# A change to a kernel

A Trainium2 kernel in raw Bass. Each change is traced through the code before it is run; then its result is given, and at the end why.

## The inputs

From the reference program:

~~~python
D_MODEL = 1024
BATCH = 1
SEQ = 1024
DEPTH = 1
HEAD_DIM = 64
BLOCK = 128
A_Q_HEADS = 6
A_KV_HEADS = 2
WINDOW = 128
A_WIDTH = A_Q_HEADS * HEAD_DIM
A_KV_WIDTH = A_KV_HEADS * HEAD_DIM
B_HEADS = 4
B_WIDTH = B_HEADS * HEAD_DIM
DECAY_RANK = 64
ICLR_RANK = 64
GATE_RANK = 128
GN_EPS = 64e-5
C_HEADS = 6
C_WIDTH = C_HEADS * HEAD_DIM
MIX_WIDTH = A_WIDTH + B_WIDTH + C_WIDTH
A_COLS = A_WIDTH + 2 * A_KV_WIDTH
B_COLS = 3 * B_WIDTH + DECAY_RANK + ICLR_RANK + GATE_RANK
C_COLS = 3 * C_WIDTH
IN_COLS = A_COLS + B_COLS + C_COLS
NUM_BUCKETS = 32
MAX_EXACT = NUM_BUCKETS // 2
MAX_DISTANCE = 128
N_EXPERTS = 16
N_GROUPS = 4
EXPERTS_PER_GROUP = N_EXPERTS // N_GROUPS
TOP_K = 2
D_FF_EXPERT = 256
LN_EPS = 1e-5
ALPHA = (2 * DEPTH) ** 0.25
BETA_INIT = (8 * DEPTH) ** -0.25
kernel_name = "hybrid_swa_rwkv7_stickbreak_grouped_moe"
_drawn_inputs = setup_inputs
def setup_inputs(seed: int = 0) -> dict:
    key = jax.random.key(seed)
    ks = iter(jax.random.split(key, 40))
    f32 = jnp.float32
    L = DEPTH
    nrm = lambda shape, s: jax.random.normal(next(ks), shape, f32) * s
    uni = lambda shape, lo, hi: jax.random.uniform(next(ks), shape, f32, lo, hi)
    return {
        "x": nrm((BATCH, SEQ, D_MODEL), 1.0),
        "ln0_g": 1.0 + nrm((D_MODEL,), 0.02),
        "ln0_b": nrm((D_MODEL,), 0.02),
        "w_in": nrm((L, D_MODEL, IN_COLS), D_MODEL ** -0.5),
        "w_out": nrm((L, MIX_WIDTH, D_MODEL), MIX_WIDTH ** -0.5 * BETA_INIT),
        "sinks": nrm((L, A_Q_HEADS), 0.5),
        "rel_bias": nrm((NUM_BUCKETS, A_Q_HEADS), 0.5),
        "shift_mu": uni((L, B_COLS), 0.0, 1.0),
        "decay_w0": uni((L, B_WIDTH), -6.0, -1.0),
        "decay_up": nrm((L, DECAY_RANK, B_WIDTH), 0.5 * DECAY_RANK ** -0.5),
        "iclr_a0": nrm((L, B_WIDTH), 0.1),
        "iclr_up": nrm((L, ICLR_RANK, B_WIDTH), ICLR_RANK ** -0.5),
        "gate_up": nrm((L, GATE_RANK, B_WIDTH), GATE_RANK ** -0.5),
        "k_k": 0.85 + nrm((L, B_WIDTH), 0.05),
        "k_a": 1.0 + nrm((L, B_WIDTH), 0.05),
        "r_k": nrm((L, B_HEADS, HEAD_DIM), 0.1),
        "lnx_g": 1.0 + nrm((L, B_WIDTH), 0.02),
        "lnx_b": nrm((L, B_WIDTH), 0.02),
        "ln1_g": 1.0 + nrm((L, D_MODEL), 0.02),
        "ln1_b": nrm((L, D_MODEL), 0.02),
        "router_w": nrm((D_MODEL, N_EXPERTS), D_MODEL ** -0.5),
        "router_bias": nrm((N_EXPERTS,), 0.01),
        "w_gate": nrm((L, N_EXPERTS, D_MODEL, D_FF_EXPERT), D_MODEL ** -0.5),
        "w_up": nrm((L, N_EXPERTS, D_MODEL, D_FF_EXPERT), D_MODEL ** -0.5),
        "w_down": nrm((L, N_EXPERTS, D_FF_EXPERT, D_MODEL), D_FF_EXPERT ** -0.5 * BETA_INIT),
        "ln2_g": 1.0 + nrm((L, D_MODEL), 0.02),
        "ln2_b": nrm((L, D_MODEL), 0.02),
    }
def setup_inputs(seed=0):
    import zlib
    import numpy as np
    out = dict(_drawn_inputs(seed))
    spreads = {}
    factors = {'sinks': 8.0,
     'decay_up': 3.05,
     'iclr_a0': 2.899,
     'lnx_g': 4.725,
     'lnx_b': 4.782,
     'ln2_g': 2.802,
     'ln2_b': 2.803}
    for name, (base, spread) in spreads.items():
        noise = np.random.default_rng([zlib.crc32(name.encode()), seed]).standard_normal(out[name].shape)
        drawn = base * np.exp(spread * noise) if base else spread * noise
        out[name] = __import__('jax').numpy.asarray(drawn.astype(out[name].dtype))
    for name, factor in factors.items():
        out[name] = (out[name] * factor).astype(out[name].dtype)
    return out
~~~

## The kernel

This version passes the check below. Parts that the changes do not touch are left out, as marked.

~~~python
from contextlib import ExitStack
import numpy as np
import concourse.bass as bass
from concourse import mybir
F32 = mybir.dt.float32
I32 = mybir.dt.int32
F32R = mybir.dt.float32r
U32 = mybir.dt.uint32
ALU = mybir.AluOpType
ACT = mybir.ActivationFunctionType
AX = mybir.AxisListType.X
P = 128
T = 1024
D = 1024
NT, ND = T // P, D // P
HALF = 512
HD = 64
# ... lines 18 to 24 left out
N_B = 8
N_CM = 18
K_TILES = (3, 4, 5, 9)
N_BUCKETS, MAX_EXACT, MAX_DISTANCE, WINDOW = 32, 16, 128, 128
N_TOEPLITZ = 384
NEG = -1e30
CLAMP = 30.0
PC = {}
# ... lines 33 to 54 left out
def bias_constants():
    dist = 255 - np.arange(N_TOEPLITZ)
# ... lines 57 to 61 left out
    hot = (np.arange(N_BUCKETS)[:, None] == bucket[None, :]) & inside[None, :]
    outside = np.broadcast_to(np.where(inside, 0.0, NEG), (N_BUCKETS, N_TOEPLITZ))
    return np.concatenate([hot, outside], axis=1)
CONST = {}
# ... lines 66 to 77 left out
N_LEVELS = 5
class Memory:
    def __init__(self, nc, start, end=229344):
        self.nc, self.at, self.end = nc, start, end
    def put(self, name, shape, dtype=F32):
        t = self.nc.alloc_sbuf_tensor_at(name, shape, dtype, offset=self.at)
        size = 4 * int(np.prod(shape[1:]))
        self.at += -(-size // 32) * 32
        assert self.at <= self.end, (name, self.at)
        return t
def bcast(ap, *dims):
    return bass.AP(ap.tensor, ap.offset, [list(ap.ap[0])] + [list(d) for d in dims])
def normalise_input(nc, ctx, x, ln_rows, w_cm, C, params, x_sb, hT, H, mem):
    sem = lambda n: ctx.enter_context(nc.semaphore(n))
# ... lines 92 to 101 left out
    const_sb, const_d, par_sb, par_d, mask_sb, mask_d = params
    with ExitStack() as inner:
        bank = [inner.enter_context(nc.psum_tensor(f"xT{d}", [P, HALF], F32)) for d in range(ND)]
        with nc.Block() as block:
            @block.sync
            def _(sp):
                for i in range(NT):
                    sp.dma_start(x_sb[:, i, :], x[i * P:(i + 1) * P, :]).then_inc(x_in[i], 16)
                for t in range(2):
                    sp.dma_start(H["w_ring"][:, t, :], w_cm[t]).then_inc(w_in[t], 16)
            @block.scalar
            def _(act):
                act.dma_start(const_sb[:], const_d).then_inc(const_in, 16)
                act.dma_start(par_sb[:], par_d).then_inc(const_in, 16)
                act.dma_start(mask_sb[:], mask_d).then_inc(const_in, 16)
                for k in range(2):
                    act.dma_start(gb[:, k, :], ln_rows[k:k + 1, :].to_broadcast([P, D])).then_inc(rows_in, 16)
                act.wait_ge(const_in, 48)
                for half in range(2):
                    i0 = 4 * half
                    act.wait_ge(aggr, i0 + 4)
                    act.activation(std[:, i0:i0 + 4], mv[:, i0:i0 + 4, 1], ACT.Sqrt, bias=LN_EPS).then_inc(std_done, 1)
                    for d in range(ND):
                        act.wait_ge(xT_done, half * ND + d + 1)
                        act.activation(hT[:, d, half * HALF:(half + 1) * HALF], bank[d][:], ACT.Identity,
                                       bias=C("ln0_b", d), scale=C("ln0_g", d)).then_inc(hT_done, 1)
            @block.vector
            def _(dve):
                for half in range(2):
                    for i in range(4 * half, 4 * half + 4):
                        dve.wait_ge(x_in[i], 16)
                        for k in range(2):
                            dve.bn_stats(stats[:, i, 6 * k:6 * k + 6],
                                         x_sb[:, i, k * HALF:(k + 1) * HALF]).then_inc(stat, 1)
                        dve.wait_ge(stat, 2 * i + 2)
                        dve.bn_aggr(mv[:, i, :], stats[:, i, :]).then_inc(aggr, 1)
                    dve.wait_ge(std_done, half + 1)
                    dve.reciprocal(rstd[:, 4 * half:4 * half + 4], std[:, 4 * half:4 * half + 4]).then_inc(rstd_done, 1)
                    dve.wait_ge(rstd_done, half + 1)
                    for i in range(4 * half, 4 * half + 4):
                        dve.tensor_scalar(x_sb[:, i, :], x_sb[:, i, :], mv[:, i, 0:1], rstd[:, i:i + 1],
                                          ALU.subtract, ALU.mult).then_inc(xn_done, 1)
            @block.tensor
            def _(pe):
                pe.wait_ge(const_in, 48)
                for half in range(2):
                    pe.wait_ge(xn_done, 4 * half + 4)
                    for d in range(ND):
                        if half:
                            pe.wait_ge(hT_done, d + 1)
                        for j in range(4):
                            mm = pe.transpose(bank[d][:, j * P:(j + 1) * P],
                                              x_sb[:, 4 * half + j, d * P:(d + 1) * P], C("ident"))
                        mm.then_inc(xT_done, 1)
PREP = ["scan", "kk", "kk2", "norm0", "norm1", "kfac", "knew", "rk", "recip", "kkn", "bonus0", "bonus1",
        "at", "rt", "ba", "bt", "kt", "pt", "bh", "kh"]
def prep_at(g, name):
    return 1 + g * len(PREP) + PREP.index(name) + 1
def project(nc, ctx, w_cm, w_v, up_d, gate_d, qk_dram, h_dram, C, hT, pm, v_tok, R, H, mem):
    sem = lambda n: ctx.enter_context(nc.semaphore(n))
# ... lines 162 to 192 left out
    with ExitStack() as inner:
        pb = [inner.enter_context(nc.psum_tensor(f"proj{b}", [P, HALF], F32)) for b in range(6)]
        sb = [inner.enter_context(nc.psum_tensor(f"small{b}", [P, HALF], F32)) for b in range(2)]
        with nc.Block() as block:
            @block.sync
            def _(sp):
                sp.dma_start(up_sb[:], up_d).then_inc(up_in, 16)
                sp.dma_start(gate_sb[:], gate_d).then_inc(up_in, 16)
                def store(u):
                    sp.wait_ge(proj_out, 2 * (N_B + u + 1))
                    sp.dma_start(qk_dram[u], stage[:, u % 2, :]).then_inc(stored[u % 2], 16)
# ... lines 204 to 223 left out
            def _(pool):
                pool.wait_ge(H["rows_in"], 32)
                for i in range(NT):
                    pool.wait_ge(H["xn_done"], i + 1)
                    if i >= 2:
                        pool.wait_ge(h_out[i % 2], 16 * (i // 2))
                    pool.tensor_tensor(hb[:, i % 2, :], x_sb[:, i, :], gb[:, 0, :], ALU.mult).then_inc(h_mul, 1)
                    pool.wait_ge(h_mul, i + 1)
                    pool.tensor_tensor(hb[:, i % 2, :], hb[:, i % 2, :], gb[:, 1, :], ALU.add).then_inc(h_done, 1)
            @block.tensor
            def _(pe):
# ... lines 235 to 260 left out
                for g in range(2):
                    cols = slice(g * P, (g + 1) * P)
                    for half in range(2):
                        hs = slice(half * HALF, (half + 1) * HALF)
                        for lhsT, rhs in ((up_sb[0:64, cols], pm[0:64, XWXA, hs]),
                                          (up_sb[64:128, cols], pm[64:128, XWXA, hs]),
                                          (gate_sb[:, cols], pm[:, XG, hs])):
# ... lines 268 to 289 left out
            def _(act):
# ... lines 291 to 318 left out
                for t in range(N_B):
                    copy_out(t)
                    if t == 2:
                        act.wait_ge(mixed, 2)
                        act.activation(pm[0:64, XWXA, :], pm[0:64, XWXA, :], ACT.Tanh).then_inc(squashed, 1)
                        act.activation(pm[:, XG, :], pm[:, XG, :], ACT.Sigmoid).then_inc(squashed, 1)
# ... lines 325 to 337 left out
                for i in range(NT):
                    act.wait_ge(v_done, i + 1)
                    act.copy(v_tok[:, i, :], pb[4 + i % 2][:]).then_inc(v_out, 1)
# ... lines 341 to 348 left out
            def _(dve):
# ... lines 350 to 356 left out
                for t in range(N_B):
# ... lines 358 to 361 left out
                    dve.scalar_tensor_tensor(pm[:, t, :], diff[:], C("mu", t), praw[:, 1:T + 1],
# ... lines 363 to 365 left out
                for g in range(2):
                    r, k, v = (pm[:, (R0, K0, V0)[j] if g == 0 else (R1, K1, V1)[j], :] for j in range(3))
# ... lines 368 to 404 left out
                    dve.tensor_tensor(k, k, Pinv[:, 0:T], ALU.mult).then_inc(prep, 1)
                    dve.tensor_copy(PT[:, g, :], Pe[:, :, CH]).then_inc(prep, 1)
                    dve.wait_ge(v_done, NT)
                    after("pt")
                    dve.tensor_tensor(per_chunk(bh[:, g, :]), per_chunk(bt[:, g, :]), at_PT, ALU.mult).then_inc(prep, 1)
                    dve.tensor_tensor(per_chunk(kh[:, g, :]), per_chunk(k), at_PT, ALU.mult).then_inc(prep, 1)
TURNS = [x for level in range(1, N_LEVELS + 1) for x in (f"T{level}", f"Y{level}", f"X{level}")][:-1]
MADE = ["turn", "A0", "A1", "A2", "A3", "AV", "X0", *TURNS, "GU", "RT", "MT"]
KEPT_ACT = ["a_tok", "bh_tok", "X0", *[x for x in TURNS if x[0] != "Y"], "GU"]
KEPT_DVE = ["kh_tok", "v_tok", "A0", "A1", "A2", "A3", "level0", "XT0", "AV",
# ... lines 415 to 421 stand in the diff
    bh_tok = R["bh_tok"]
    kh_tok = R["kh_tok"]
    v_tok = mem.put("vb_tok", [P, NT, 256])
    Am = mem.put("chunk_products", [P, 2, 4, 512])
    XT = mem.put("inverse_T", [P, 2, 4, P])
    X = mem.put("inverse", [P, 2, 4, P])
    Tm = mem.put("inverse_step", [P, 2, 4, P])
    GU = mem.put("gu", [P, 2, 2, 4, HD])
    RT, S = R["RT"], R["S"]
    MT = mem.put("state_map", [P, 2, 4, P])
    made = [sem("made0"), sem("made1")]
    kept_act = [sem("kept_act0"), sem("kept_act1")]
    kept_dve = [sem("kept_dve0"), sem("kept_dve1")]
    z_done, s_done, y_done, y_out = sem("z_done"), sem("s_done"), sem("y_done"), sem("y_out")
    def cols4(ap):
        return ap.rearrange("p (h t) -> p h t", h=4)
    def part(st, hh, kind, ar):
        at = kind * 256 + ar * P
        return Am[:, st, hh, at:at + P]
    with ExitStack() as inner:
# ... lines 442 to 447 stand in the diff
                    n = i // 2
                    B = bank[3 * st:3 * st + 3]
                    act_has = lambda x: pe.wait_ge(kept_act[st], upto(KEPT_ACT, n, x))
                    dve_has = lambda x: pe.wait_ge(kept_dve[st], upto(KEPT_DVE, n, x))
                    ts = slice(i * P, (i + 1) * P)
                    if name == "turn":
                        if n:
                            pe.wait_ge(kept_dve[st], n * len(KEPT_DVE))
                        for g in range(2):
                            pe.transpose(B[0][:, g * P:(g + 1) * P], AR[:, g, i, 0, :], C("ident"))
                            pe.transpose(B[0][:, (2 + g) * P:(3 + g) * P], bh[:, g, ts], C("ident"))
                            pe.transpose(B[1][:, g * P:(g + 1) * P], kh[:, g, ts], C("ident"))
                            mm = pe.transpose(B[1][:, (2 + g) * P:(3 + g) * P], pm[:, (V0, V1)[g], ts], C("ident"))
                    elif name[0] == "A" and name != "AV":
# ... lines 462 to 465 left out
                        elif hh == 1:
                            dve_has("v_tok")
# ... lines 468 to 471 left out
                        pe.matmul(dst[:, 0:256], pm[e * HD:(e + 1) * HD, (K0, K1)[g], ts], ar, start=True, stop=True)
                        mm = pe.matmul(dst[:, 256:512], bt[e * HD:(e + 1) * HD, g, ts], ar, start=True, stop=True)
                    elif name == "AV":
                        dve_has("A3")
                        for hh in range(4):
                            mm = pe.matmul(B[1][:, hh * HD:(hh + 1) * HD], part(st, hh, 0, 0),
                                           v_tok[:, i, hh * HD:(hh + 1) * HD], start=True, stop=True)
# ... lines 479 to 512 left out
                def outputs_and_state(st, i):
# ... lines 514 to 517 left out
                    for g in range(2):
                        for e in range(2):
# ... lines 520 to 523 left out
                            mm = pe.matmul(dst, v_tok[:, i, hh * HD:(hh + 1) * HD], part(st, hh, 0, 1),
                                           start=False, stop=i == 0, skip_group_check=True)
                    pe.wait_ge(kept_dve[st], upto(KEPT_DVE, n, "MT3"))
                    for cc in range(2):
# ... lines 528 to 539 left out
                        for g in range(2):
# ... lines 541 to 543 left out
                            mm = pe.matmul(dst, kh_tok[rows, i, g * P:(g + 1) * P], v_tok[rows, i, g * P:(g + 1) * P],
# ... lines 545 to 556 left out
            def _(act):
# ... lines 558 to 573 left out
                for i in range(0, NT, 2):
# ... lines 575 to 577 left out
                    for st in range(2):
                        act.wait_ge(y_done, i + st + 1)
                        cols = slice((i + st) * P, (i + st + 1) * P)
                        for g in range(2):
                            ins = act.copy(mixT[:, 3 + g, cols], ybank[:, g * P:(g + 1) * P])
                        ins.then_inc(y_out, 1)
            @block.vector
            def _(dve):
                def step(name, st, i):
# ... lines 587 to 594 left out
                    elif name == "v_tok":
                        dve.tensor_copy(v_tok[:, i, :], B[1][:, 256:512]).then_inc(done, 1)
# ... lines 597 to 614 left out
                    elif name[0] == "Y":
                        was_made(name)
                        level = int(name[1]) - 1
                        dve.copy_predicated(XT[:, st, :, :], bcast(masks[:, level * P:(level + 1) * P], [0, 4], [1, P]),
# ... lines 619 to 626 left out
                        cc, g = q // 2, q % 2
                        dve.scalar_tensor_tensor(MT[:, st, q, :], C("ident"), PT[:, g, 2 * i + cc:2 * i + cc + 1],
                                                 B[cc][:, g * P:(g + 1) * P], ALU.mult, ALU.add).then_inc(done, 1)
                for i in range(0, NT, 2):
                    for name in KEPT_DVE:
                        for st in range(2):
                            step(name, st, i + st)
                    for c in range(2 * i, min(2 * i + 4, NCH - 1)):
                        dve.wait_ge(z_done, c + 1)
                        dve.tensor_tensor(S[:, (c + 1) % 2, :, :], zbank[:, 0:256].rearrange("p (g v) -> p g v", g=2),
# ... lines 637 to 643 stand in the diff
    ring = 4
    ex = upper.put("exp_z", [P, ring, HALF])
    sp = mem.put("softplus", [P, ring, HALF])
    w = mem.put("weights", [P, ring, HALF])
    acc = mem.put("later_softplus", [P, 3, HALF])
    late_end = mem.at
    zeros = mem.put("zeros", [P, P])
    qa = mem.put("window_qk", [P, 4, T])
    rel = mem.put("rel_bias", [32, 8])
    hot = mem.put("bucket_one_hot", [32, 2, N_TOEPLITZ])
    toep = mem.put("toeplitz_rows", [8, N_TOEPLITZ])
    bias = mem.put("bias", [P, 6, 256])
    sink = mem.put("sink", [P, 8])
    late = Memory(nc, start, late_end)
    L = late.put("logits", [P, 2, 6, 256])
    Pr = late.put("probs", [P, 2, 6, 256])
    PrT = late.put("probs_T", [P, 2, 12, P])
    st = late.put("softmax_stats", [P, 2, 6, 8])
# ... lines 662 to 668 stand in the diff
    RAW, MASKED = -1, 0
    sp_at = lambda u, step: 2 * (u + 1) + step
    acc_done, s_done, w_raw, w_done, av_done, o_out = (sem(f"sb_{n}") for n in ("acc", "s", "w_raw", "w", "av", "o"))
    zero_done, toep_made, toep_kept, toep_out, bias_in = (sem(n) for n in ("zero_done", "toep_made", "toep_kept", "toep_out", "bias_in"))
    l_made, l_kept, stat, stat2, p_done, p_norm, pT_made, pT_kept, o_made, o_kept = (
        sem(f"win_{n}") for n in ("l_made", "l_kept", "stat", "stat2", "p", "p_norm", "pT_made", "pT_kept", "o_made", "o_kept"))
    groups = [(h, qg) for h in range(6) for qg in range(2)]
    diag = [kb >= 4 * qg for _, qg, kb in UNITS]
    first = [kb == 4 * qg + 3 for _, qg, kb in UNITS]
    last = [kb == 0 for _, _, kb in UNITS]
# ... lines 679 to 685 left out
    def norm_part(v):
        g, half = v // 2, v % 2
        hs = slice(half * HALF, (half + 1) * HALF)
        return g, hs, mixT[:, 3 + g, hs]
    NZ = 5
    with ExitStack() as inner:
        gb = inner.enter_context(nc.psum_tensor("norm_bank", [P, HALF], F32))
        zb = [inner.enter_context(nc.psum_tensor(f"z{b}", [P, HALF], F32)) for b in range(NZ)]
        ob = [inner.enter_context(nc.psum_tensor(f"o{b}", [P, HALF], F32)) for b in range(2)]
        tb = zb[NZ - 1]
# ... lines 696 to 710 stand in the diff
                        sp_.wait_ge(toep_kept, 1)
                        sp_.dma_start(toep_dram, toep[0:6, :].unsqueeze(1).to_broadcast([6, P, N_TOEPLITZ])).then_inc(toep_out, 16)
# ... lines 713 to 722 stand in the diff
                    pe.wait_ge(qk_in[t % 2], 32 * (t // 2 + 1))
                    if u >= NZ:
                        pe.wait_ge(w_raw, u - NZ + 1)
                    elif u == NZ - 1:
                        pe.wait_ge(toep_kept, 1)
                    pe.matmul(zb[u % NZ][:, c0[u]:], qk[rows, t % 2, 1, kb * P:(kb + 1) * P],
                              qk[rows, t % 2, 0, qg * HALF + c0[u]:(qg + 1) * HALF],
                              start=True, stop=True).then_inc(z_done, 1)
                def suffix(u):
                    pe.wait_ge(sp_step, sp_at(u, MASKED))
# ... lines 733 to 740 left out
                def values(u):
# ... lines 742 to 745 left out
                        pe.wait_ge(o_out, g - 1)
                    rows = slice((h % 2) * HD, (h % 2 + 1) * HD)
                    pe.matmul(ob[g % 2][rows, c0[u]:], v_tok[:, kb, h * HD:(h + 1) * HD], w[:, u % ring, c0[u]:],
                              start=first[u], stop=last[u], skip_group_check=True).then_inc(av_done, 1)
                def norm(lag, v):
                    if lag == 0:
                        pe.matmul(gb[:], C("head_mean"), norm_part(v)[2], start=True, stop=True).then_inc(mean_done, 1)
                    elif lag == 2:
                        pe.wait_ge(squared, v + 1)
                        pe.wait_ge(centred, v + 1)
# ... lines 756 to 761 stand in the diff
                    if u + 2 < N:
                        scores(u + 2)
                    if u and u - 1 < N:
                        suffix(u - 1)
                    if u >= 2:
                        values(u - 2)
            @block.scalar
            def _(act):
                def weights(u):
                    act.wait_ge(s_done, u + 1)
# ... lines 772 to 790 left out
                        norm(*norm_at[u])
                    if u < N:
                        act.wait_ge(z_done, u + 1)
                        if u >= ring:
                            act.wait_ge(sp_step, sp_at(u - ring, RAW))
                        b = ex[:, u % ring, c0[u]:]
                        act.activation(b, zb[u % NZ][:, c0[u]:], ACT.Exp).then_inc(e_done, 1)
                        act.wait_ge(e_done, u + 1)
                        act.activation(b, b, ACT.Ln, bias=1.0).then_inc(l_done, 1)
                    if u >= 2:
                        weights(u - 2)
# ... lines 802 to 811 stand in the diff
                        if v:
                            dve.wait_ge(gn_done, v)
                        dve.tensor_tensor(yc[:], norm_part(v)[2], gb[:], ALU.subtract).then_inc(centred, 1)
                    if u < N:
                        dve.wait_ge(l_done, u + 1)
                        if u >= ring:
                            dve.wait_ge(s_done, u - ring + 1)
                            dve.wait_ge(acc_done, 2 * adds[u - ring])
                        d = slice(c0[u], c0[u] + P)
                        dve.scalar_tensor_tensor(sp[:, u % ring, c0[u]:], ex[:, u % ring, c0[u]:], CLAMP,
                                                 zb[u % NZ][:, c0[u]:], ALU.min, ALU.max).then_inc(sp_step, 1)
# ... lines 823 to 829 left out
                    if u >= 2:
                        v = u - 2
                        dve.wait_ge(w_raw, v + 1)
                        if diag[v]:
                            dve.copy_predicated(w[:, v % ring, c0[v]:c0[v] + P], masks[:, N_LEVELS * P:(N_LEVELS + 1) * P],
# ... lines 835 to 837 left out
                        if last[v]:
# ... lines 839 to 842 left out
                            dve.tensor_copy(mixT[rows, 5 + h // 2, qg * HALF:(qg + 1) * HALF], ob[g % 2][rows, :]
# ... lines 844 to 874 left out
    with ExitStack() as inner:
        lb = inner.enter_context(nc.psum_tensor("logit_banks", [P, 4 * HALF], F32))
        pTb = inner.enter_context(nc.psum_tensor("prob_banks", [P, 3 * HALF], F32))
        ob = inner.enter_context(nc.psum_tensor("out_bank", [P, HALF], F32))
        blocks = lambda n: (1,) if n == 0 else (0, 1)
        keys = [slice(P, 256) if n == 0 else slice(0, 256) for n in range(NT)]
        with nc.Block() as block:
            @block.tensor
            def _(pe):
                pe.wait_ge(qa_in, 64)
                def logits(n):
# ... lines 886 to 888 left out
                    for e in range(2):
                        rows = slice(e * HD, (e + 1) * HD)
                        for j in range(3):
                            at = e * 2 * HALF + j * 256
                            mm = pe.matmul(lb[:, at + lo:at + 256], qa[rows, j, n * P:(n + 1) * P],
# ... lines 894 to 904 left out
                def outputs(n):
# ... lines 906 to 908 left out
                    for h in range(6):
                        e, j = h // 3, h % 3
                        for kb in blocks(n):
                            mm = pe.matmul(ob[e * HD:(e + 1) * HD, j * P:(j + 1) * P],
                                           v_tok[:, n - 1 + kb, 384 + e * HD:384 + (e + 1) * HD], PrT[:, n % 2, 2 * h + kb, :],
# ... lines 914 to 925 left out
            def _(act):
                def exponentials(n):
                    b = n % 2
                    act.wait_ge(stat, 4 * (n + 1))
                    if n >= 2:
                        act.wait_ge(pT_made, n - 1)
                    for h in range(6):
                        act.activation(Pr[:, b, h, keys[n]], L[:, b, h, keys[n]], ACT.Exp, bias=st[:, b, 1, h:h + 1],
                                       accum_out=st[:, b, 2, h:h + 1])
                    act.activation(st[:, b, 3, 0:6], st[:, b, 3, 0:6], ACT.Exp).then_inc(p_done, 1)
                exponentials(0)
                for n in range(NT):
                    if n + 1 < NT:
                        exponentials(n + 1)
                    act.wait_ge(pT_made, n + 1)
                    if n >= 2:
                        act.wait_ge(o_made, n - 1)
                    if n == 0:
                        act.copy(PrT[:, 0, :, :].rearrange("p (h k) q -> p h k q", k=2)[:, :, 1, :],
                                 pTb[:].rearrange("p (h k q) -> p h k q", h=6, k=2)[:, :, 1, :]).then_inc(pT_kept, 1)
                    else:
                        act.copy(PrT[:, n % 2, :, :].rearrange("p a q -> p (a q)"), pTb[:]).then_inc(pT_kept, 1)
            @block.vector
            def _(dve):
# ... lines 950 to 977 left out
                dve.wait_ge(rel_in, 48)
                logits(0)
                for n in range(NT + 1):
# ... lines 981 to 984 left out
                    if n:
                        dve.wait_ge(o_made, n)
                        dve.tensor_copy(mixT[:, 0:3, (n - 1) * P:n * P],
                                        ob[:, 0:3 * P].rearrange("p (j q) -> p j q", j=3)).then_inc(o_kept, 1)
N_EXPERTS, N_GROUPS, PER_GROUP, TOP_K, FF = 16, 4, 4, 2, 256
MAX_BLOCKS = TOP_K * T // P + N_EXPERTS - 1 + 1
MIN_BLOCKS = TOP_K * T // P
PLAN_ENDS = MAX_BLOCKS + 1
PLAN = PLAN_ENDS + N_EXPERTS
EXPERTS_AT = 108672
W_COLS = 2 * ND * FF + 2 * D
N_WBUF = 3
SPARE_ROW = TOP_K * T
SLOT_BLOCKS = MAX_BLOCKS + 1
# ... lines 999 to 1014 left out
def mix_and_route(nc, ctx, wgu_d, wd_d, h_dram, h1_dram, rows4, rw_d, rb_d, route_d, C, mixT, w_out, w_out_in, K, mem):
    sem = lambda n: ctx.enter_context(nc.semaphore(n))
    h1, rows, gates, slots, plan = K["h1"], K["rows"], K["gates"], K["slots"], K["plan"]
    hb_at = mem.at
    hb = mem.put("h_in", [P, 2, D])
    r_at = mem.at
    r = mem.put("residual", [P, 2, D])
# ... lines 1022 to 1032 left out
    at_place = nc.alloc_sbuf_tensor_at("at_place", [P, TOP_K * NT, P], F32, offset=hb_at)
    in_block = nc.alloc_sbuf_tensor_at("in_block", [P, TOP_K * NT, SLOT_BLOCKS], F32, offset=r_at)
    block_ids = nc.alloc_sbuf_tensor_at("block_ids", [P, TOP_K * NT, SLOT_BLOCKS, 2], F32,
                                        offset=r_at + 4 * TOP_K * NT * SLOT_BLOCKS)
# ... lines 1037 to 1054 left out
    with ExitStack() as inner:
        mb = [inner.enter_context(nc.psum_tensor(f"m{b}", [P, HALF], F32)) for b in range(4)]
        xb = [inner.enter_context(nc.psum_tensor(f"rx{b}", [P, HALF], F32)) for b in range(2)]
        rbk = inner.enter_context(nc.psum_tensor("router_bank", [P, HALF], F32))
        cb = inner.enter_context(nc.psum_tensor("count_bank", [P, HALF], F32))
        with nc.Block() as block:
            @block.sync
            def _(sp):
                for k in range(4):
                    sp.dma_start(rows[:, k, :], rows4[k:k + 1, :].to_broadcast([P, D])).then_inc(par_in, 16)
                sp.dma_start(rw[:].rearrange("p k e -> p (k e)"), rw_d).then_inc(par_in, 16)
                sp.dma_start(rb[:], rb_d.to_broadcast([P, 16])).then_inc(par_in, 16)
                sp.dma_start(rc[:], route_d.to_broadcast([P, N_ROUTE])).then_inc(par_in, 16)
                for i in range(NT):
                    if i >= 2:
                        sp.wait_ge(resid, 2 * (i - 1))
                    sp.dma_start(hb[:, i % 2, :], h_dram[i * P:(i + 1) * P, :]).then_inc(h_in[i % 2], 16)
                    if i >= 2:
                        sp.wait_ge(h1_done, i - 1)
                        sp.dma_start(h1_dram[(i - 2) * P:(i - 1) * P, :], h1[:, i - 2, :]).then_inc(h1_out, 16)
                for i in range(NT - 2, NT):
                    sp.wait_ge(h1_done, i + 1)
                    sp.dma_start(h1_dram[i * P:(i + 1) * P, :], h1[:, i, :]).then_inc(h1_out, 16)
                for e in range(2):
                    load_expert(sp, e, K, wgu_d, wd_d)
                sp.wait_ge(h1_out, 16 * NT)
            @block.tensor
            def _(pe):
                def mix(i, between=None):
                    for half in range(2):
# ... lines 1085 to 1089 left out
                        for k in range(ND):
                            mm = pe.matmul(mb[n % 4][:], mixT[:, k, i * P:(i + 1) * P],
                                           w_out[:, k, half * HALF:(half + 1) * HALF], start=k == 0, stop=k == ND - 1)
# ... lines 1093 to 1105 left out
                pe.wait_ge(w_out_in, 16)
# ... lines 1107 to 1125 left out
            def _(act):
                for i in range(NT):
                    act.wait_ge(ln_aggr, i + 1)
                    act.activation(std[:, i, 0:1], mv[:, i, 1:2], ACT.Sqrt, bias=LN_EPS).then_inc(ln_std, 1)
                    act.wait_ge(xT_made, i + 1)
                    if i:
                        act.wait_ge(r_made, i)
                    for d in range(ND):
                        act.activation(xT[:, d, :], xb[d // 4][:, (d % 4) * P:(d % 4 + 1) * P], ACT.Identity,
                                       bias=C("ln1_b", d), scale=C("ln1_g", d)).then_inc(xT_kept, 1)
                act.wait_ge(r_made, NT)
                act.activation(score[:].rearrange("p i e -> p (i e)"), rbk[:, 0:P], ACT.Sigmoid).then_inc(scored, 1)
            @block.gpsimd
            def _(pool):
                for k in range(TOP_K):
                    pool.iota(ids[:, k, :, 0], pattern=[[P, NT]], base=0, channel_multiplier=1).then_inc(ids_done, 1)
                    pool.iota(ids[:, k, :, 1], pattern=[[P, NT]], base=k * T - SPARE_ROW, channel_multiplier=1).then_inc(ids_done, 1)
                pool.wait_ge(par_in, 16 * 7)
                for i in range(NT):
                    pool.wait_ge(xn, i + 1)
                    pool.tensor_tensor(h1[:, i, :], r[:, i % 2, :], rows[:, 0, :], ALU.mult).then_inc(h1_mul, 1)
                    pool.wait_ge(h1_mul, i + 1)
                    pool.tensor_tensor(h1[:, i, :], h1[:, i, :], rows[:, 1, :], ALU.add).then_inc(h1_done, 1)
# ... lines 1149 to 1321 left out
def load_expert(eng, e, K, wgu_d, wd_d):
# ... lines 1323 to 1325 left out
    eng.dma_start(K["experts"][:, w, n:n + 2 * D], wd_d[e, :, :]).then_inc(K["experts_in"][w], 16)
def experts(nc, ctx, h1_dram, y_dram, wgu_d, wd_d, out, C, K, mem):
    sem = lambda n: ctx.enter_context(nc.semaphore(n))
# ... lines 1329 to 1331 left out
    WD = W[:, :, 2 * ND * FF:2 * ND * FF + 2 * D].rearrange("p w (k f) -> p w k f", k=2)
# ... lines 1333 to 1337 left out
    xg = mem.put("slot_rows", [P, 2, D])
# ... lines 1339 to 1342 left out
    y = mem.put("slot_out", [P, 2, D])
# ... lines 1344 to 1355 left out
    with ExitStack() as inner:
        gub = inner.enter_context(nc.psum_tensor("gu_bank", [P, HALF], F32))
        xb = [inner.enter_context(nc.psum_tensor(f"xg_bank{b}", [P, HALF], F32)) for b in range(2)]
        ab = inner.enter_context(nc.psum_tensor("act_bank", [P, HALF], F32))
        yb = [inner.enter_context(nc.psum_tensor(f"y_bank{b}", [P, HALF], F32)) for b in range(4)]
        with nc.Block() as block:
            @block.sync
            def _(sp):
                load = lambda e: load_expert(sp, e, K, wgu_d, wd_d)
                def signal(e):
                    sp.wait_ge(w_in[weight_buffer(e)], 32 * (e // N_WBUF + 1))
                    sp.nop().then_inc(w_ready, 1)
                load(2)
                signal(0)
                for e in range(N_WBUF, N_EXPERTS):
                    signal(e - N_WBUF + 1)
                    at = PLAN_ENDS + e - N_WBUF
                    sp.wait_ge(stored, sp.value_load(plan[0:1, at:at + 1], min_val=0, max_val=MAX_BLOCKS) + 1)
                    load(e)
                for e in range(N_EXPERTS - N_WBUF + 1, N_EXPERTS):
                    signal(e)
# ... lines 1377 to 1550 left out
def combine(nc, ctx, y_dram, out, K, mem):
    sem = lambda n: ctx.enter_context(nc.semaphore(n))
    h1, rows, gates = K["h1"], K["rows"], K["gates"]
    R = 3
    yg = mem.put("y_rows", [P, R, TOP_K, D])
    f = mem.put("sum", [P, R, D])
    o = mem.put("normed", [P, R, D])
# ... lines 1558 to 1567 left out
        def _(sp):
            def load(i):
                if i >= R:
                    sp.wait_ge(y2_done, i - R + 1)
                for k in range(TOP_K):
                    sp.dma_start(yg[:, i % R, k, :], y_dram[k * T + i * P:k * T + (i + 1) * P, :]
                                 ).then_inc(y_in[i % R], 16)
            for i in range(R):
                load(i)
            for i in range(NT):
                if i + R < NT:
                    load(i + R)
                sp.wait_ge(bias_pool, i + 1)
                sp.wait_ge(bias_dve, i + 1)
                sp.dma_start(out[i * P:(i + 1) * P, :], o[:, i % R, :]).then_inc(o_out[i % R], 16)
            for b in range(R):
                sp.wait_ge(o_out[b], 16 * len(range(b, NT, R)))
        @block.scalar
        def _(act):
            def first(i):
                act.wait_ge(y_in[i % R], 32 * (i // R + 1))
                if i >= R:
                    act.wait_ge(xn, i - R + 1)
                act.activation(f[:, i % R, :], yg[:, i % R, 0, :], ACT.Copy, scale=gates[:, 0, i:i + 1]).then_inc(y1_done, 1)
            first(0)
            for i in range(NT):
                if i + 1 < NT:
                    first(i + 1)
                act.wait_ge(aggr, i + 1)
                act.activation(std[:, i, 0:1], mv[:, i, 1:2], ACT.Sqrt, bias=LN_EPS).then_inc(dev, 1)
                act.wait_ge(shift, i + 1)
                if i >= R:
                    act.wait_ge(o_out[i % R], 16 * (i // R))
                act.activation(o[:, i % R, :], f[:, i % R, :], ACT.Identity, bias=std[:, i, 2:3],
                               scale=std[:, i, 1:2]).then_inc(xn, 1)
        @block.gpsimd
        def _(pool):
            for i in range(NT):
                b = i % R
                pool.wait_ge(xn, i + 1)
                pool.tensor_tensor(o[:, b, :], o[:, b, :], rows[:, 2, :], ALU.mult).then_inc(gain, 1)
                pool.wait_ge(gain, i + 1)
                pool.tensor_tensor(o[:, b, HALF:], o[:, b, HALF:], rows[:, 3, HALF:], ALU.add).then_inc(bias_pool, 1)
        @block.vector
        def _(dve):
            def add_bias(i):
                dve.wait_ge(gain, i + 1)
                dve.tensor_tensor(o[:, i % R, 0:HALF], o[:, i % R, 0:HALF], rows[:, 3, 0:HALF], ALU.add).then_inc(bias_dve, 1)
            for i in range(NT):
                b = i % R
                dve.wait_ge(y1_done, i + 1)
                dve.scalar_tensor_tensor(f[:, b, :], yg[:, b, 1, :], gates[:, 1, i:i + 1], f[:, b, :],
                                         ALU.mult, ALU.add).then_inc(y2_done, 1)
                dve.wait_ge(y2_done, i + 1)
                dve.scalar_tensor_tensor(f[:, b, :], h1[:, i, :], ALPHA, f[:, b, :], ALU.mult, ALU.add).then_inc(f_done, 1)
                dve.wait_ge(f_done, i + 1)
                for k in range(2):
                    dve.bn_stats(stats[:, i, 6 * k:6 * k + 6], f[:, b, k * HALF:(k + 1) * HALF]).then_inc(stat, 1)
                dve.wait_ge(stat, 2 * i + 2)
                dve.bn_aggr(mv[:, i, :], stats[:, i, :]).then_inc(aggr, 1)
                if i >= 2:
                    add_bias(i - 2)
                dve.wait_ge(dev, i + 1)
                dve.reciprocal(std[:, i, 1:2], std[:, i, 0:1]).then_inc(inv, 1)
                dve.wait_ge(inv, i + 1)
                dve.scalar_tensor_tensor(std[:, i, 2:3], mv[:, i, 0:1], -1.0, std[:, i, 1:2],
                                         ALU.mult, ALU.mult).then_inc(shift, 1)
            add_bias(NT - 2)
            add_bias(NT - 1)
def hybrid_decoder(nc, d, out, dbg=None, stop=None):
    h_dram = nc.dram_tensor("h_scratch", [T, D], F32).ap()
    toep_dram = nc.dram_tensor("toeplitz_scratch", [6, P, N_TOEPLITZ], F32).ap()
    h1_dram = nc.dram_tensor("h1_scratch", [T, D], F32).ap()
    y_dram = nc.dram_tensor("y_scratch", [SPARE_ROW + 1, D], F32).ap()
    qk_dram = nc.dram_tensor("qk_scratch", [N_CM - N_B, P, T], F32).ap()
    with ExitStack() as ctx:
        keep = Memory(nc, 17408)
        const_sb = keep.put("const_sb", [P, N_CONST])
        par_sb = keep.put("par_sb", [P, N_PC])
        mask_sb = keep.put("mask_sb", [P, (N_LEVELS + 1) * P], I32)
        def C(name, k=0, n=None):
            if name in CONST:
                at, width = CONST[name]
                return const_sb[:, at:at + width]
            at = PC[name][0] + k
            return par_sb[:, at:at + (n or 1)]
        early = keep.at
        v_tok = keep.put("v_tok", [P, NT, HALF])
        spent = keep.at
        pm = keep.put("mixed_channels", [P, N_B, T])
        R = {"AR": keep.put("ar", [P, 2, NT, 2, P]), "bt": keep.put("bt", [P, 2, T])}
        wv_at = keep.at
        R["bh"], R["kh"] = keep.put("bh", [P, 2, T]), keep.put("kh", [P, 2, T])
        R["wv"] = nc.alloc_sbuf_tensor_at("wv_sb", [P, ND, HALF], F32, offset=wv_at)
        gate_at = keep.at
        R["g"], R["bonus"] = keep.put("gate", [P, 2, T]), keep.put("bonus", [P, 2, T])
        R["PT"] = keep.put("chunk_decay", [P, 2, NCH])
        zone = keep.at
        hT = keep.put("hT", [P, ND, T])
        mixT = nc.alloc_sbuf_tensor_at("mixT", [P, ND, T], F32, offset=zone)
        work = keep.at
        for name, tile in (("bh_tok", 0), ("kh_tok", 5)):
            R[name] = nc.alloc_sbuf_tensor_at(name, [P, NT, 256], F32, offset=zone + tile * 4 * T)
        R["RT"] = nc.alloc_sbuf_tensor_at("r_total", [P, 2, 2, P], F32, offset=zone + 2 * 4 * T)
# ... lines 1672 to 1677 stand in the diff
             "gb": nc.alloc_sbuf_tensor_at("ln0_rows", [P, 2, D], F32, offset=ar_at + 8 * D)}
        for name in ("xn_done", "rows_in"):
            H[name] = ctx.enter_context(nc.semaphore(name))
        H["w_in"] = [ctx.enter_context(nc.semaphore(f"w_in{b}")) for b in range(2)]
        after_ring = work + 8 * ND * P
        late = Memory(nc, early, zone)
        K = {"h1": late.put("h1", [P, NT, D]), "rows": late.put("ln_rows", [P, 4, D]),
             "gates": late.put("gates", [P, 2, NT]), "slots": late.put("slots", [P, 2, NT], I32),
             "plan": late.put("plan", [1, PLAN], I32), "ids": late.put("slot_ids", [P, SLOT_BLOCKS, 2], I32)}
        first = EXPERTS_AT
        step = (work + 4 * ND * D - first) // 8 * 4
        assert late.at < first and first + 4 * W_COLS <= zone and first + 2 * step + 4 * W_COLS <= 229344
        K["experts"] = bass.AP(nc.alloc_sbuf_tensor_at("expert_weights", [P, (2 * step) // 4 + W_COLS], F32, offset=first), 0,
                               [[(2 * step) // 4 + W_COLS, P], [step // 4, N_WBUF], [1, W_COLS]])
        K["experts_in"] = [ctx.enter_context(nc.semaphore(f"expert_in{b}")) for b in range(N_WBUF)]
        stages = {
            "normalise": lambda: normalise_input(
                nc, ctx, d["x"], d["ln_rows"], d["w_cm"], C,
# ... lines 1696 to 1704 stand in the diff
            "experts": lambda: experts(nc, ctx, h1_dram, y_dram, d["w_gate_up"], d["w_down"], out, C, K,
                                       Memory(nc, late.at, first)),
            "combine": lambda: combine(nc, ctx, y_dram, out, K, Memory(nc, late.at)),
        }
        for name, stage in stages.items():
            stage()
            if stop == name:
                break
        if dbg is not None:
            dbg(nc, ctx, dict(hT=hT, pm=pm, ob=mixT[:, 3:5, :], v_tok=v_tok, mixT=mixT, par_sb=par_sb, h_dram=h_dram, qk_dram=qk_dram, h1_dram=h1_dram, **R, **K), out)
def lay_out(v):
# ... lines 1716 to 1723 left out
    for g in range(2):
        for kind in range(3):
            at = 256 * kind + P * g
            b_tiles.append(w[:, b0 + at:b0 + at + P])
            mus.append(mu[at:at + P])
# ... lines 1729 to 1733 left out
    o = v["w_out"][0]
    w_out = np.concatenate([o[HD * (j + 3 * e):HD * (j + 3 * e + 1)] for j in range(3) for e in range(2)] + [o[384:]])
# ... lines 1736 to 1740 left out
    return {
# ... lines 1742 to 1744 left out
        "masks": np.ascontiguousarray(level_masks()),
# ... lines 1746 to 1749 left out
        "w_out": f(w_out.reshape(ND, P, D).transpose(1, 0, 2).reshape(P, ND * D)),
        "w_gate_up": f(np.concatenate([v["w_gate"][0], v["w_up"][0]], axis=2).reshape(N_EXPERTS, ND, P, 2 * FF)
                       .transpose(0, 2, 1, 3).reshape(N_EXPERTS, P, ND * 2 * FF)),
        "w_down": f(v["w_down"][0].reshape(N_EXPERTS, 2, P, D).transpose(0, 2, 1, 3).reshape(N_EXPERTS, P, 2 * D)),
# ... lines 1754 to 1761 left out
def kernel(**inputs):
# ... lines 1763 to 1768 left out
    out = nc.dram_tensor("result", (T, D), F32, kind="ExternalOutput").ap()
    hybrid_decoder(nc, d, out)
    done = run_bass_kernel_spmd(nc, [arrays], core_ids=[0])
    return done.results[0]["result"].reshape(1, T, D)
~~~

## The check

Each version is built for the chip and then run in the instruction-level simulator with its race detector on. The run must end, and the outputs must be finite and agree with the reference within bounds. A version can fail by a data race, a semaphore race, a deadlock, NaN or inf, wrong values, a read of memory that it has not written, or a refusal by the build. The simulator fills memory that was never written with NaN and refuses most reads of bytes that still belong to an earlier tile. The race detector takes semaphore waits and drains, with what follows from them, as order. Queue order serves between TensorE's matmuls and transposes, except in the row-tile case below; on another engine it does not order a compute instruction's write after an earlier compute instruction's read, whatever the distance. It also counts as data races, when nothing orders them, two engines on one PSUM bank and 32-partition quadrant, reads included; two matmuls from different row tiles of one tiling mode into one bank and quadrant; and two Pool instructions in which different Q7 cores both read or both write the same 16 partitions, the cores being counted from each operand's start partition. A wait on an engine's compute instruction covers its earlier compute instructions. Most reads of SBUF or PSUM bytes last written under another tensor's name are refused, padding included.

## Change 1, to the kernel above

~~~diff
--- before.py
+++ after.py
@@ -415,7 +415,7 @@
             *[x for x in TURNS if x[0] == "Y"], "RT", "MT0", "MT1", "MT2", "MT3"]
 def upto(steps, n, name):
     return n * len(steps) + steps.index(name) + 1
-def rwkv(nc, ctx, C, masks, pm, R, mixT, mem):
+def rwkv(nc, ctx, qk_dram, qk, qk_in, C, masks, pm, R, mixT, mem):
     sem = lambda n: ctx.enter_context(nc.semaphore(n))
     AR, bt, bh, kh, gT, PT, bonus = (R[n] for n in ("AR", "bt", "bh", "kh", "g", "PT", "bonus"))
     XR = mem.put("x_rhs", [P, NT, 4, 2, HD])
@@ -442,6 +442,10 @@
         bank = [inner.enter_context(nc.psum_tensor(f"rw{b}", [P, HALF], F32)) for b in range(8)]
         ybank, zbank = bank[6], bank[7]
         with nc.Block() as block:
+            @block.sync
+            def _(sp):
+                for k in range(2):
+                    sp.dma_start(qk[:, 0, k, :], qk_dram[3 * k]).then_inc(qk_in[0], 16)
             @block.tensor
             def _(pe):
                 def step(name, st, i):
@@ -637,7 +641,7 @@
                                           bcast(C("head_ones"), [0, 2], [1, P]), ALU.mult).then_inc(s_done, 1)
 UNITS = [(h, qg, kb) for h in range(6) for qg in range(2) for kb in range(4 * qg + 3, -1, -1)]
 GN_FIRST, GN_EVERY, GN_LAGS = 6, 12, 8
-def attend(nc, ctx, w_out_d, w_out, w_out_in, qk_dram, toep_dram, rel_d, hot_d, sinks_d, C, masks, v_tok, mixT, R, mem, upper):
+def attend(nc, ctx, w_out_d, w_out, w_out_in, qk_dram, toep_dram, rel_d, hot_d, sinks_d, C, masks, v_tok, mixT, R, qk_in, mem, upper):
     sem = lambda n: ctx.enter_context(nc.semaphore(n))
     start = mem.at
     qk = mem.put("qk", [P, 2, 2, T])
@@ -662,7 +666,6 @@
     yc, y2 = mem.put("y_centred", [P, HALF]), mem.put("y_squared", [P, HALF])
     mean_done, centred, squared, var_done, log_var, gn_rstd, gn_scaled, gn_gain, gn_bonus, gn_done = (
         sem(f"gn_{n}") for n in ("mean", "centred", "squared", "var", "log_var", "rstd", "scaled", "gain", "bonus", "done"))
-    qk_in = [sem("qk_in0"), sem("qk_in1")]
     qa_in, rel_in = sem("qa_in"), sem("rel_in")
     z_done, e_done, l_done = (sem(f"sb_{n}") for n in ("z", "exp", "log"))
     sp_step = sem("sb_softplus")
@@ -696,15 +699,15 @@
         with nc.Block() as block:
             @block.sync
             def _(sp_):
-                sp_.dma_start(w_out[:].rearrange("p k d -> p (k d)"), w_out_d).then_inc(w_out_in, 16)
                 sp_.dma_start(rel[:, 0:6], rel_d).then_inc(rel_in, 16)
                 sp_.dma_start(hot[:].rearrange("p a m -> p (a m)"), hot_d).then_inc(rel_in, 16)
                 sp_.dma_start(sink[:, 0:6], sinks_d.to_broadcast([P, 6])).then_inc(rel_in, 16)
                 for t in range(3):
                     if t == 2:
                         sp_.wait_ge(av_done, 24)
-                    sp_.dma_start(qk[:, t % 2, 0, :], qk_dram[t]).then_inc(qk_in[t % 2], 16)
-                    sp_.dma_start(qk[:, t % 2, 1, :], qk_dram[3 + t]).then_inc(qk_in[t % 2], 16)
+                    if t:
+                        sp_.dma_start(qk[:, t % 2, 0, :], qk_dram[t]).then_inc(qk_in[t % 2], 16)
+                        sp_.dma_start(qk[:, t % 2, 1, :], qk_dram[3 + t]).then_inc(qk_in[t % 2], 16)
                     if t == 1:
                         for k in range(4):
                             sp_.dma_start(qa[:, k, :], qk_dram[6 + k]).then_inc(qa_in, 16)
@@ -713,10 +716,9 @@
                         sp_.wait_ge(toep_out, 16)
                         sp_.dma_start(bias[:], bass.AP(toep_dram.tensor, 127, [[N_TOEPLITZ - 1, P], [P * N_TOEPLITZ, 6], [1, 256]])
                                       ).then_inc(bias_in, 16)
+                        sp_.dma_start(w_out[:].rearrange("p k d -> p (k d)"), w_out_d).then_inc(w_out_in, 16)
             @block.tensor
             def _(pe):
-                pe.wait_ge(rel_in, 48)
-                pe.matmul(tb[0:6, 0:N_TOEPLITZ], rel[:, 0:6], hot[:, 0, :], start=True, stop=True).then_inc(toep_made, 1)
                 def scores(u):
                     h, qg, kb = UNITS[u]
                     rows, t = slice((h % 2) * HD, (h % 2 + 1) * HD), h // 2
@@ -756,6 +758,8 @@
                         pe.matmul(gb[:], C("head_mean"), y2[:], start=True, stop=True).then_inc(var_done, 1)
                 scores(0)
                 scores(1)
+                pe.wait_ge(rel_in, 48)
+                pe.matmul(tb[0:6, 0:N_TOEPLITZ], rel[:, 0:6], hot[:, 0, :], start=True, stop=True).then_inc(toep_made, 1)
                 for u in range(N + 2):
                     if u in norm_at:
                         norm(*norm_at[u])
@@ -802,10 +806,11 @@
             @block.vector
             def _(dve):
                 dve.memset(zeros[:], 0.0).then_inc(zero_done, 1)
-                dve.wait_ge(toep_made, 1)
-                dve.tensor_tensor(toep[0:6, :], tb[0:6, 0:N_TOEPLITZ], hot[0:6, 1, :], ALU.add).then_inc(toep_kept, 1)
                 dve.wait_ge(zero_done, 1)
                 for u in range(N + 2):
+                    if u == 1:
+                        dve.wait_ge(toep_made, 1)
+                        dve.tensor_tensor(toep[0:6, :], tb[0:6, 0:N_TOEPLITZ], hot[0:6, 1, :], ALU.add).then_inc(toep_kept, 1)
                     if norm_at.get(u, (1, 0))[0] == 0:
                         v = norm_at[u][1]
                         dve.wait_ge(mean_done, v + 1)
@@ -1672,6 +1677,8 @@
         R["S"] = nc.alloc_sbuf_tensor_at("state", [P, 2, 2, P], F32, offset=zone + 2 * 4 * T + 4 * 512)
         w_out = nc.alloc_sbuf_tensor_at("w_out", [P, ND, D], F32, offset=work)
         w_out_in = ctx.enter_context(nc.semaphore("w_out_in"))
+        qk = nc.alloc_sbuf_tensor_at("qk_ahead", [P, 2, 2, T], F32, offset=spent)
+        qk_in = [ctx.enter_context(nc.semaphore(f"qk_in{b}")) for b in range(2)]
         ar_at = spent + 4 * N_B * T
         H = {"x_sb": pm, "w_ring": nc.alloc_sbuf_tensor_at("w_ring", [P, 2, ND * P], F32, offset=work),
              "hb": nc.alloc_sbuf_tensor_at("h_rows", [P, 2, D], F32, offset=ar_at),
@@ -1696,9 +1703,9 @@
                 (const_sb, d["consts"], par_sb, d["params"], mask_sb, d["masks"]), pm, hT, H, Memory(nc, after_ring)),
             "project": lambda: project(nc, ctx, d["w_cm"], d["w_v"], d["up"], d["gate_up"], qk_dram, h_dram, C, hT,
                                        pm, v_tok, R, H, Memory(nc, after_ring)),
-            "rwkv": lambda: rwkv(nc, ctx, C, mask_sb, pm, R, mixT, Memory(nc, work)),
+            "rwkv": lambda: rwkv(nc, ctx, qk_dram, qk, qk_in, C, mask_sb, pm, R, mixT, Memory(nc, work)),
             "attend": lambda: attend(nc, ctx, d["w_out"], w_out, w_out_in, qk_dram, toep_dram, d["rel_bias"], d["bucket_hot"], d["sinks"], C, mask_sb,
-                                     v_tok, mixT, R, Memory(nc, spent, gate_at), Memory(nc, work + 4 * ND * D)),
+                                     v_tok, mixT, R, qk_in, Memory(nc, spent, gate_at), Memory(nc, work + 4 * ND * D)),
             "route": lambda: mix_and_route(nc, ctx, d["w_gate_up"], d["w_down"], h_dram, h1_dram, d["ln_rows"][2:6, :], d["router_w"],
                                            d["router_bias"], d["route"], C, mixT, w_out, w_out_in, K,
                                            Memory(nc, late.at, first)),
~~~

### Trace

1. The hunks in order.
- `rwkv` gains the arguments `qk_dram, qk, qk_in`.
- `rwkv` gains a sync queue with two DMAs into `qk[:, 0, k, :]` from `qk_dram[0]` and `qk_dram[3]`, each adding 16 to `qk_in[0]`.
- `attend` takes `qk_in` as an argument; its own `qk = mem.put("qk", [P, 2, 2, T])` stays.
- The local `qk_in` semaphores of `attend` go.
- `attend`, sync: the `w_out` load leaves the head of the queue; the `t == 0` loads of `qk` are skipped.
- The `w_out` load is issued after the `bias` load, inside `t == 1`.
- TensorE: the `rel_in` wait and the Toeplitz matmul into `tb` move behind `scores(0)` and `scores(1)`.
- VectorE: the `toep_made` wait and the add into `toep` move to trip `u == 1`.
- `hybrid_decoder` allocates `qk_ahead` at `offset=spent` and two semaphores `qk_in0`, `qk_in1`.
- The stage table passes these on.

2. What lies at `spent`? The lines are `spent = keep.at` and then `pm = keep.put("mixed_channels", [P, N_B, T])`. So `pm` starts at `spent` and has 8 tiles of 4 × 1024 = 4096 bytes. `qk_ahead` is [P, 2, 2, T] fp32, 16384 bytes from `spent`. Slot 0 holds 2 × 4096 bytes: `qk[:, 0, 0, :]` covers bytes 0 to 4095, which is `pm[:, 0, :]`, and `qk[:, 0, 1, :]` covers bytes 4096 to 8191, which is `pm[:, 1, :]`. The new DMAs overwrite tiles 0 and 1 of `pm` on all 128 partitions.

3. When do the DMAs run? The new sync body has no wait. Both DMAs issue at the start of the `rwkv` block. Whatever order the block boundary gives after `project` also serves the read of `qk_dram`, which `store(u)` fills; the closing waits of `project` on `stored` are in lines left out. Inside the block nothing waits on `qk_in[0]`, and the sync queue waits on none of `made`, `kept_act`, `kept_dve`.

4. Does `rwkv` read tiles 0 or 1 of `pm`? The printed reads are `pm[:, (V0, V1)[g], ts]` in step "turn" and `pm[e * HD:(e + 1) * HD, (K0, K1)[g], ts]` in steps A0 to A3. The values of `R0, K0, V0, R1, K1, V1, XWXA, XG` are in lines left out. The printed lines bound them. In `project`, trip `t == 2` of the ScalarE loop does `act.wait_ge(mixed, 2)` and then applies Tanh to `pm[0:64, XWXA, :]` and Sigmoid to `pm[:, XG, :]`. The VectorE loop writes `pm[:, t, :]` for `t` in `range(N_B)` in rising order. A count of 2 on `mixed` covering both tiles fits `XWXA` and `XG` as tiles 0 and 1. The six tiles of `lay_out`, `for g in range(2): for kind in range(3): b_tiles.append(...)`, then fill 2 to 7 as r, k, v per group: R0 2, K0 3, V0 4, R1 5, K1 6, V1 7. On that reading `rwkv` touches tiles 3, 4, 6, 7, that is bytes 12288 and up. The two low-rank tiles are consumed in `project` by the matmuls against `up_sb` and `gate_sb`. The printed reads of `rwkv` stay clear of bytes 0 to 8191, so no race between the new DMAs and TensorE follows from the printed lines.

5. Who writes slot 0 of the tensor that `scores` reads? `attend` does not receive the new `qk`; only `qk_in` is passed. Its first allocation is `qk = mem.put("qk", [P, 2, 2, T])` with `mem = Memory(nc, spent, gate_at)`, so `alloc_sbuf_tensor_at("qk", ..., offset=spent)`. The address equals that of `qk_ahead`, the shape too, and the name differs. The loads by hand:
- t = 0: skipped by `if t:`.
- t = 1: slot 1 of "qk", `qk_in[1]` reaches 32.
- t = 2: after `av_done` 24, slot 0 of "qk", `qk_in[0]` goes 32 to 64.
Before t = 2 no instruction writes slot 0 under the name "qk". The last writer of those bytes is the pair of DMAs into "qk_ahead".

6. The first read. `scores(0)`: `UNITS[0] = (0, 0, 3)`, so h = 0, t = 0, rows 0 to 63. It passes `pe.wait_ge(qk_in[0], 32)`, met by the two DMAs of `rwkv` (16 + 16). The matmul then reads `qk[rows, 0, 1, 384:512]` and `qk[rows, 0, 0, c0[0]:512]` through the tensor named "qk". These bytes were last written under "qk_ahead". The check refuses most reads of bytes last written under another tensor's name. `scores(0)` is now the first TensorE work of the block and depends on no timing, so the refusal comes on every schedule. The values would be right on the chip; the name is what fails.

7. The semaphore counts. `qk_in[t % 2]` is awaited at `32 * (t // 2 + 1)`: 32 on semaphore 0, 32 on semaphore 1, 64 on semaphore 0. Each wait equals the full total issued so far. The t = 2 increments come after `av_done` 24, hence after the t = 0 matmuls passed their wait; each head has 4 + 8 = 12 units, so 24 ends heads 0 and 1. No wait can be met by a mixture of increments.

8. The moved Toeplitz matmul: a cycle? TensorE order: `scores(0)`, `scores(1)`, Toeplitz matmul, then trip u = 0 `scores(2)`, u = 1 `scores(3)` and `suffix(0)`, u = 2 `scores(4)`, which waits `toep_kept` 1 since `u == NZ - 1`. VectorE reaches `u == 1` after trip 0, which needs `l_done` 1, from `z_done` 1, from `scores(0)`. Then it waits `toep_made`, which needs only `rel_in` 48 from the three first DMAs. `toep_kept` follows and frees `scores(4)` and the sync queue. The chain has no loop. `tb` is `zb[4]`, written by TensorE, read by VectorE after `toep_made`, rewritten after `toep_kept`; the other engines are on `zb[0]` to `zb[3]` meanwhile.

9. The moved `rel_in` wait. `scores(0)` and `scores(1)` read neither `rel` nor `hot`. VectorE reads `hot[0:6, 1, :]` behind `toep_made`, which follows the `rel_in` wait. The order holds.

10. The moved `w_out` load. It writes `work` to `work + 32768`, apart from `upper`, which starts at `work + 4 * ND * D`. It still adds 16 once, and `pe.wait_ge(w_out_in, 16)` in `mix_and_route` guards its reader. The t = 2 loads queue behind it and wait only on `av_done`.

11. The build. Two semaphores go and two come, so the count is unchanged. `qk_ahead` takes no new space. The DMAs are fp32 to fp32, [128, 1024], on the sync queue, which is legal.

12. Weighing. Step 6 gives a fault certain on every schedule: the matmul of `scores(0)` reads slot 0 of "qk", last written as "qk_ahead". An earlier fault in `rwkv` would need a K or V tile at index 0 or 1, which step 4 finds unlikely from the `mixed` count of 2. The semaphores, the Toeplitz move and the `w_out` move close. The forecast is a refused read of bytes held under another tensor's name, at the first matmul of `attend`.

Verdict before the run: it reads memory that it has not written, or goes out of bounds (chance of passing: 5 in 100).

### Result

The version read memory that it had not written, or went out of bounds.

~~~text
RuntimeError: Attempt to read data for sbuf tensor qk_2893 (id: 61) accessed memory that's potentially conflicting with
  - qk_ahead_69 (line 1680, 
~~~

## Trying a fix

Step 6 found this fault. The message's `qk_2893` is the tensor that `attend` makes with `mem.put("qk", ...)`; `qk_ahead_69` (line 1680, where the message is cut) is the one `rwkv` fills at the same bytes. A repair must let both stages use one tensor.

~~~diff
--- before.py
+++ after.py
@@ -642,8 +642,8 @@
 UNITS = [(h, qg, kb) for h in range(6) for qg in range(2) for kb in range(4 * qg + 3, -1, -1)]
 GN_FIRST, GN_EVERY, GN_LAGS = 6, 12, 8
-def attend(nc, ctx, w_out_d, w_out, w_out_in, qk_dram, toep_dram, rel_d, hot_d, sinks_d, C, masks, v_tok, mixT, R, qk_in, mem, upper):
+def attend(nc, ctx, w_out_d, w_out, w_out_in, qk_dram, toep_dram, rel_d, hot_d, sinks_d, C, masks, v_tok, mixT, R, qk, qk_in, mem, upper):
     sem = lambda n: ctx.enter_context(nc.semaphore(n))
     start = mem.at
-    qk = mem.put("qk", [P, 2, 2, T])
+    mem.at += 4 * 2 * 2 * T
     ring = 4
     ex = upper.put("exp_z", [P, ring, HALF])
@@ -1706,5 +1706,5 @@
             "rwkv": lambda: rwkv(nc, ctx, qk_dram, qk, qk_in, C, mask_sb, pm, R, mixT, Memory(nc, work)),
             "attend": lambda: attend(nc, ctx, d["w_out"], w_out, w_out_in, qk_dram, toep_dram, d["rel_bias"], d["bucket_hot"], d["sinks"], C, mask_sb,
-                                     v_tok, mixT, R, qk_in, Memory(nc, spent, gate_at), Memory(nc, work + 4 * ND * D)),
+                                     v_tok, mixT, R, qk, qk_in, Memory(nc, spent, gate_at), Memory(nc, work + 4 * ND * D)),
             "route": lambda: mix_and_route(nc, ctx, d["w_gate_up"], d["w_down"], h_dram, h1_dram, d["ln_rows"][2:6, :], d["router_w"],
                                            d["router_bias"], d["route"], C, mixT, w_out, w_out_in, K,
~~~

With one tensor passed to both stages, `scores(0)` reads the name that the early DMAs wrote. `mem.at` still advances by 16384 bytes, so every later address in `attend` stays. The counts on `qk_in` stay 32, 32 and 64. What remains is that `pm` tiles 0 and 1 are likely, not certainly, spent in `rwkv`, and that left-out lines likely close the `qk_dram` stores in `project`. Both risks look small. Chance of passing: 90 in 100.

The patched version passed the check.

The run confirms that the naming refusal is gone and that the whole change then passes; the patched version was not run on a chip. By the code, addresses, transfers and waits are the same as in the failing version, so the patch only quiets the check, over bytes that were already ordered. It gives up no part of the change. The forecast guessed at left-out lines for `pm` and `qk_dram`, and a pass does not prove the tile indices.

## Why change 1 failed

The check's own rule decides: most reads of bytes last written under another tensor's name are refused, even where address, shape and dtype agree. In the kernel before the change the t = 0 loads wrote slot 0 under the name "qk" first. The printed part of the message names no instruction; `scores(0)` is the likely reader. The wait on `qk_in[0]` orders the data, so by the code only the checker objects; the chip case is not run.

The trace in hindsight. Steps 5 and 6 decided it, and they hold. Step 4 rested on a guess at the left-out tile indices `XWXA`, `XG`, `K0`, `V0`, and step 3 on left-out waits of `project`. The patched version keeps the same two DMAs in `rwkv` and the same moved Toeplitz and `w_out` lines. Its pass in the simulator bears out that the accesses of steps 3, 4, 8 and 10 raise no fault there, though it does not confirm the guessed indices themselves.

To carry over. When a load is hoisted into an earlier stage through a new `alloc_sbuf_tensor_at` alias, check that the consuming stage reads the loaded bytes through that same tensor. A second tensor at the address is refused only where it reads bytes that were last written under the other name, so for the first read of each slot, name the tensor under which its bytes were last written.
